# A change to a kernel

A Trainium2 kernel in raw Bass. Each change is traced through the code before it is run; then its result is given, and at the end why.

## The inputs

From the reference program:

~~~python
D_MODEL = 1024
BATCH = 1
SEQ = 1024
DEPTH = 1
HEAD_DIM = 64
MIX_WIDTH = D_MODEL
A_WIDTH = MIX_WIDTH // 2
A_Q_HEADS = A_WIDTH // HEAD_DIM
A_KV_HEADS = A_Q_HEADS // 4
A_GROUP = A_Q_HEADS // A_KV_HEADS
A_KV_WIDTH = A_KV_HEADS * HEAD_DIM
WINDOW = 128
BLOCK = 128
SPAN = BLOCK + 2 * WINDOW
B_WIDTH = MIX_WIDTH - A_WIDTH
B_HEADS = B_WIDTH // (2 * HEAD_DIM)
B_VDIM = 2 * HEAD_DIM
ROPE_THETA = 10000.0
EPS = 1e-6
SCALE = 1.0 / math.sqrt(HEAD_DIM)
NEG = -1e30
IN_SIZES = (A_WIDTH, A_KV_WIDTH, A_KV_WIDTH, A_WIDTH, B_WIDTH, B_WIDTH, B_WIDTH, B_WIDTH)
IN_WIDTH = sum(IN_SIZES)
IN_SPLITS = tuple(int(v) for v in np.cumsum(IN_SIZES)[:-1])
kernel_name = "hymba_swa_sink_diffattn_adaln_encoder"
_drawn_inputs = setup_inputs
def setup_inputs(seed: int = 0) -> dict:
    key = jax.random.key(seed)
    ks = jax.random.split(key, 20)
    f32 = jnp.float32
    nrm = lambda k, shape, s: jax.random.normal(k, shape, f32) * s
    L = DEPTH
    return {
        "x": nrm(ks[0], (BATCH, SEQ, D_MODEL), 1.0),
        "c": nrm(ks[1], (BATCH, D_MODEL), 1.0),
        "positions": (jnp.arange(SEQ, dtype=jnp.int32)[None, :]
                      + jax.random.randint(ks[2], (BATCH, 1), 0, 4096, dtype=jnp.int32)),
        "w_ada": nrm(ks[3], (L, D_MODEL, 3 * D_MODEL), D_MODEL ** -0.5),
        "b_ada": nrm(ks[4], (L, 3 * D_MODEL), 0.02),
        "norm_gain": 1.0 + nrm(ks[5], (L, D_MODEL), 0.05),
        "w_in": nrm(ks[6], (L, D_MODEL, IN_WIDTH), D_MODEL ** -0.5),
        "q_norm_a": 1.0 + nrm(ks[7], (L, HEAD_DIM), 0.05),
        "k_norm_a": 1.0 + nrm(ks[8], (L, HEAD_DIM), 0.05),
        "sink_a": nrm(ks[9], (L, A_Q_HEADS), 0.5),
        "q_norm_b": 1.0 + nrm(ks[10], (L, HEAD_DIM), 0.05),
        "k_norm_b": 1.0 + nrm(ks[11], (L, HEAD_DIM), 0.05),
        "lambda_q1": nrm(ks[12], (L, HEAD_DIM), 0.1),
        "lambda_k1": nrm(ks[13], (L, HEAD_DIM), 0.1),
        "lambda_q2": nrm(ks[14], (L, HEAD_DIM), 0.1),
        "lambda_k2": nrm(ks[15], (L, HEAD_DIM), 0.1),
        "subln_gain": 1.0 + nrm(ks[16], (L, B_VDIM), 0.05),
        "w_out": nrm(ks[17], (L, MIX_WIDTH, D_MODEL), MIX_WIDTH ** -0.5),
    }
def setup_inputs(seed=0):
    import zlib
    import numpy as np
    out = dict(_drawn_inputs(seed))
    spreads = {}
    factors = {'b_ada': 3.169,
     'norm_gain': 3.053,
     'q_norm_a': 8.0,
     'k_norm_a': 8.0,
     'sink_a': 8.0,
     'q_norm_b': 8.0,
     'k_norm_b': 8.0,
     'lambda_q1': 8.0,
     'lambda_k1': 6.333,
     'lambda_q2': 64.0,
     'lambda_k2': 8.0,
     'subln_gain': 3.91}
    for name, (base, spread) in spreads.items():
        noise = np.random.default_rng([zlib.crc32(name.encode()), seed]).standard_normal(out[name].shape)
        drawn = base * np.exp(spread * noise) if base else spread * noise
        out[name] = __import__('jax').numpy.asarray(drawn.astype(out[name].dtype))
    for name, factor in factors.items():
        out[name] = (out[name] * factor).astype(out[name].dtype)
    return out
~~~

## The kernel

This version passes the check below. Parts that the changes do not touch are left out, as marked.

~~~python
import numpy as np
from contextlib import ExitStack
import concourse.bass as bass
from concourse import mybir
F32 = mybir.dt.float32
F32R = mybir.dt.float32r
I32 = mybir.dt.int32
ACT = mybir.ActivationFunctionType
ALU = mybir.AluOpType
AXX = mybir.AxisListType.X
P = 128
S = 1024
D = 1024
HD = 64
NT = S // P
NK = D // P
CW = 512
HB = 4
HA = 8
GA = 2
NFULL = 6
NPROJ = (NFULL + 1) * NT
EPS = 1e-6
LAMBDA_INIT = 0.2
ROPE_THETA = 10000.0
MAGIC = 1.5 * 2.0 ** 23
PI_IN = 3.1415925
MASKED = -2.0 ** 100
def columns(parts):
    at, out = 0, {}
    for name, n in parts:
        out[name] = (at, at + n)
        at += n
    return out, at
PARAMS, N_PARAMS = columns((("gain", 4 * HD), ("gain_swapped", 4 * HD), ("sink", HA), ("subln", 2 * HD),
                            ("lambdas", 4 * HD), ("c", NK), ("b_shift", NK), ("b_scale", NK),
                            ("norm_gain", NK)))
CONSTS, N_CONSTS = columns((("identity", P), ("halves", HD), ("ones", P), ("band", 3 * P), ("inv_freq", HD // 2),
                            ("gain_scale", 4 * HD), ("swap_scale", 4 * HD)))
def two_pi_parts():
    rest, parts = 2 * np.pi, []
    for _ in range(3):
        step = 2.0 ** (np.floor(np.log2(rest)) - 8)
        parts.append(float(np.floor(rest / step) * step))
        rest -= parts[-1]
    return parts + [float(np.float32(rest))]
def hymba_kernel(nc, x, w_ada, w_in, w_kv, w_out, params, positions, b_gate, consts, out, debug=None):
    gates_dram = nc.dram_tensor("gates_dram", [S, D], F32, kind="Internal").ap()
    mem = ExitStack()
    def sb(name, shape, dt=F32):
        return mem.enter_context(nc.sbuf_tensor(name, shape, dt))
    def sem(name):
        return mem.enter_context(nc.semaphore(name))
    def phase_tensors(makers):
        with ExitStack() as scope:
            return [scope.enter_context(nc.sbuf_tensor(n, s, d)) for n, s, d in makers]
    with mem:
        cst = sb("cst", [P, N_CONSTS])
        par = sb("par", [P, N_PARAMS])
        ident_r = sb("ident_r", [P, P], F32R)
        gate_row = sb("gate_row", [P, D])
        small = sb("small", [P, 128])
        kv_a = sb("kv_a", [P, NT, 4 * HD])
        q_a = sb("q_a", [P, NT, HA * HD])
        def const(name):
            return cst[:, CONSTS[name][0]:CONSTS[name][1]]
        def param(name):
            return par[:, PARAMS[name][0]:PARAMS[name][1]]
        first = [("qk_b", [P, 2, NT, CW], F32), ("v_b", [P, NT, CW], F32)]
        (qk_b, v_b, h_hi, h_lo, w_hi, w_lo, w_raw, sq, rot, cos_sin, tab, stat) = phase_tensors(first + [
            ("h_hi", [P, NK, S], F32R), ("h_lo", [P, NK, S], F32R),
            ("w_hi", [P, NK, CW], F32R), ("w_lo", [P, NK, CW], F32R),
            ("w_raw", [P, 4, CW], F32), ("sq", [P, 2, CW], F32), ("rot", [P, 2, CW], F32),
            ("cos_sin", [P, 2, NT, HD // 2], F32), ("tab", [P, 2, NT, HD], F32),
            ("stat", [P, 4, NT, HA], F32)])
        hold, mod_acc = phase_tensors([("hold_qkv", [P, 3, NT, CW], F32), ("mod_acc", [P, 2 * D], F32)])
        (_, y_b, o_tb, prob, q1t, q2t, kt, q_st, k_st, v_hi, v_lo, at_hi, at_lo, bst) = phase_tensors([
            ("hold_qkv2", [P, 3, NT, CW], F32),
            ("y_b", [P, NT, CW], F32), ("o_tb", [P, 2, 2 * P], F32), ("prob", [P, 2, 2, S], F32),
            ("q1t", [P, 2, S], F32R), ("q2t", [P, 2, S], F32R), ("kt", [P, 2, S], F32R),
            ("q_st", [P, NT, 2, 3, HD], F32R), ("k_st", [P, NT, 2, 2, HD], F32R),
            ("v_hi", [P, NT, P], F32R), ("v_lo", [P, NT, P], F32R),
            ("at_hi", [P, NT, 2, 2 * P], F32R), ("at_lo", [P, NT, 2, 2 * P], F32R),
            ("bst", [P, 8, NT], F32)])
        lower = [("wo_hi", [P, NK, D], F32R), ("ka_st", [P, NT, GA, 2, HD], F32R), ("wo_raw", [P, 2, D], F32),
                 ("hold_yb", [P, NT, CW], F32), ("wo_lo", [P, NK, D], F32R)]
        (wo_hi, ka_st, wo_raw, _, wo_lo, prob_a, o_ta, qa_st, va_st, mask, kta, qa1, qa2, pt_hi, pt_lo,
         ast) = phase_tensors(lower + [
            ("prob_a", [P, 4, 3 * P], F32), ("o_ta", [P, GA, 4 * P], F32),
            ("qa_st", [P, HA, 3, HD], F32R), ("va_st", [P, 3, GA, 2, HD], F32R), ("mask", [P, 3 * P], F32R),
            ("kta", [P, GA, S], F32R), ("qa1", [P, 2, HA, P], F32R), ("qa2", [P, 2, HA, P], F32R),
            ("pt_hi", [P, GA, 3, 4 * P], F32R), ("pt_lo", [P, GA, 3, 4 * P], F32R),
            ("ast", [P, 2, 8, HA], F32)])
        (_, _, _, _, _, x_res, gates, y_cat, y_sq, yt_hi, yt_lo, o_out, cst3) = phase_tensors(
            [(n + "_", s, d) for n, s, d in lower] + [
            ("x_res", [P, 3, D], F32), ("gates", [P, 3, D], F32), ("y_cat", [P, 2, D], F32),
            ("y_sq", [P, CW], F32), ("yt_hi", [P, 2, NK, P], F32R), ("yt_lo", [P, 2, NK, P], F32R),
            ("o_out", [P, 2, D], F32), ("cst3", [P, 4, NT, HB], F32)])
        ps = [mem.enter_context(nc.psum_tensor(f"ps{i}", [P, 2, 512], F32)) for i in range(4)]
        acc = [ps[i // 2][:, i % 2, :] for i in range(4)]
        silu_c, scale_a, shift_b = small[:, 0:8], small[:, 8:16], small[:, 16:24]
        x_ssq, x_ms, x_std, x_rstd = (small[:, 24 + 8 * i:32 + 8 * i] for i in range(4))
        ones, neg_lam = small[:, 56:57], small[:, 57:58]
        lam_sum, lam_exp = small[:, 58:60], small[:, 60:62]
        pos_f = small[:, 72:80]
        neg_sink = small[:, 88:96]
        pos_i = small[:, 64:72].bitcast(I32)
        ada = qk_b[:, :, :, :].rearrange("p a t c -> p (a t c)").rearrange("p (s n) -> p s n", s=4)
        x_t = [v_b[:, :, :].rearrange("p t c -> p (t c)").rearrange("p (k s) -> p k s", k=NK // 2),
               q_a[:, :, :].rearrange("p t c -> p (t c)").rearrange("p (k s) -> p k s", k=NK // 2)]
        x_in = kv_a[:, :, :].rearrange("p t c -> p (t c)").rearrange("p (s n) -> p s n", s=2)
        gate_in = v_b[:, :, :].rearrange("p t c -> p (t c)").rearrange("p (s n) -> p s n", s=4)
        ang = sq[:, :, :].rearrange("p a c -> p (a c)")[:, 0:NT * HD // 2]
        ang_n, ang_r = (rot[:, i, 0:NT * HD // 2] for i in range(2))
        ang_c = sq[:, 1, 0:NT * HD // 2]
        load = sem("load")
        ada_in = [sem(f"ada_in{i}") for i in range(4)]
        ada_sum = sem("ada_sum")
        x_loaded = [sem(f"x_loaded{i}") for i in range(2)]
        x_squared, x_mean, x_root = sem("x_squared"), sem("x_mean"), sem("x_root")
        x_recip, x_normed, x_turned, x_kept = sem("x_recip"), sem("x_normed"), sem("x_turned"), sem("x_kept")
        setup_dve, setup_act, trig_step = sem("setup_dve"), sem("setup_act"), sem("trig_step")
# ... lines 123 to 144 left out
        a_qk, a_max, a_neg, a_exp, a_turn, a_hi, a_lo = (sem("a_qk"), sem("a_max"), sem("a_neg"), sem("a_exp"),
                                                         sem("a_turn"), sem("a_hi"), sem("a_lo"))
        a_pv, a_ot, a_back, a_y = sem("a_pv"), sem("a_ot"), sem("a_back"), sem("a_y")
        a_mask = sem("a_mask")
        a_sink, a_sink_exp, a_den = sem("a_sink"), sem("a_sink_exp"), sem("a_den")
# ... lines 150 to 159 left out
        ROPE0 = 2
        BANK0 = 1
        Y0 = 1
        def heads(ap, n):
            return ap.rearrange("p (h d) -> p h d", h=n)
        def wait_apart(name, engine, semaphore, value):
            engine.wait_ge(semaphore, value)
            if not isinstance(value, int):
                engine.sem_inc(carrier[name], 1)
        STEP0 = 6
        def steps(engine, step, after_exponentials):
            for s in range(STEP0):
                step(0, s, True)
            with engine.Fori(0, HB - 1) as h:
                for s in range(STEP0, STEP0 + NT):
                    step(h, s, True)
            for s in range(STEP0, STEP0 + NT):
                step(HB - 1, s, s < NT)
                if s == NT:
                    after_exponentials()
        def tile_steps(engine, step):
            def both(i0):
                for parity in range(2):
                    for s in range(4):
                        step(i0 + parity, parity, s)
            both(0)
            with engine.Fori(1, NT // 2 - 1) as half:
                both(half * 2)
            both(NT - 2)
            for s in range(4):
                step(NT, 0, s)
            step(NT + 1, 1, 0)
        def exists(i):
            return not isinstance(i, int) or 0 <= i < NT
        def n_keys(i):
            return 2 if isinstance(i, int) and i in (0, NT - 1) else 3
        def pair_before(i, s):
            return (i, s - 1) if s else (i - 1, 3)
        def head_q(h):
            return qk_b[:, 0, :, bass.ds(h * P, P)].rearrange("p t (c d) -> p t c d", c=2)
        def head_k(h):
            return qk_b[:, 1, :, bass.ds(h * P, P)].rearrange("p t (c d) -> p t c d", c=2)
        block = mem.enter_context(nc.Block())
        @block.sync
        def _(sp):
            sp.dma_start(par[:, :], params).then_inc(load, 16)
            sp.dma_start(cst[:, :], consts).then_inc(load, 16)
            sp.dma_start(pos_i, positions).then_inc(load, 16)
            for k in range(NK):
                if k >= 4:
                    sp.wait_ge(ada_sum, k - 3)
                sp.dma_start(ada[:, k % 4, :], w_ada[k * P:(k + 1) * P, 0:2 * D]).then_inc(ada_in[k % 4], 16)
                if k >= 2:
                    sp.wait_ge(x_turned, k - 1)
                sp.dma_start(x_in[:, k % 2, :], x[k * P:(k + 1) * P, :]).then_inc(x_loaded[k % 2], 16)
                if k < 4:
                    sp.dma_start(w_raw[:, k, :], w_in[k, :, :]).then_inc(w_loaded[k], 16)
            with sp.Fori(0, NFULL - 1) as ci:
                for k in range(4, 4 + NK):
                    sp.wait_ge(w_ready, ci * NK + k - 3)
                    sp.dma_start(w_raw[:, k % 4:k % 4 + 1, :],
                                 w_in[bass.ds(ci * NK + k, 1), :, :].rearrange("o p n -> p o n")
                                 ).then_inc(w_loaded[k % 4], 16)
# ... lines 223 to 229 left out
            for k in range(NK):
                if k >= 2:
                    sp.wait_ge(wo_split, 2 * (k - 1))
                sp.dma_start(wo_raw[:, k % 2, :], w_out[k * P:(k + 1) * P, :]).then_inc(wo_in[k % 2], 16)
            sp.wait_ge(a_y, NT)
            sp.dma_start(o_out[:, 0, :], b_gate.broadcast_to([P, D])).then_inc(bg_in, 16)
# ... lines 236 to 246 left out
        def _(pool):
# ... lines 248 to 261 left out
            def tables(g, m0):
                wait_apart("pool", pool, rope_done, ROPE0 + m0)
                gain = heads(param("gain"), 4)[:, bass.ds(g, 1), :].rearrange("p o (e d) -> p o e d", e=2)
                swap = heads(param("gain_swapped"), 4)[:, bass.ds(g, 1), :].rearrange("p o (e d) -> p o e d", e=2)
                for i, w in enumerate((gain, swap)):
                    for e in range(2):
                        dst = tab[:, i, :, :].rearrange("p t (e d) -> p t e d", e=2)[:, :, e, :]
                        pool.tensor_tensor(dst, cos_sin[:, i, :, :],
                                           w[:, :, e, :].broadcast_to([P, NT, HD // 2]),
                                           ALU.mult).then_inc(table_done, 1)
            def norm_chunk(ci, g, place, n_heads):
                tables(g, g * NT)
                wait_apart("pool", pool, table_done, 4 * g + 4)
                for t in range(NT):
                    wait_apart("pool", pool, bank_free[t % 4], 2 * ci + t // 4 + 1 + BANK0)
                    rope(place(t), n_heads, t, g * NT + t)
# ... lines 278 to 288 left out
            for k in range(NK):
                if k >= 4:
                    pool.wait_ge(gate_sum, k - 3)
                pool.dma_start(gate_in[:, k % 4, :], w_ada[k * P:(k + 1) * P, 2 * D:3 * D]
                               ).then_inc(gate_loaded[k % 4], 16)
            norm_chunk(5, 2, lambda t: q_a[:, t, :], HA)
            norm_chunk(6, 3, lambda t: kv_a[:, t, 0:2 * HD], GA)
            wait_apart("pool", pool, rope_done, ROPE0 + 4 * NT)
            for b in range(4):
# ... lines 298 to 300 left out
            def hi(dst, src, done):
                one = ones
                while len(one.shape) < len(src.shape):
                    one = one.unsqueeze(1)
                pool.tensor_tensor(dst, src, one.broadcast_to(list(src.shape)), ALU.mult).then_inc(done, 1)
            def lo(dst, src, high, done):
                pool.tensor_tensor(dst, src, high.bitcast(F32), ALU.subtract).then_inc(done, 1)
            def stage_high(h, c):
                if c == 0:
                    wait_apart("pool", pool, b_set, 6 * h)
                hi(q_st[:, :, c, 0, :], head_q(h)[:, :, c, :], b_stage)
                hi(q_st[:, :, c, 2, :], head_q(h)[:, :, c, :], b_stage)
                hi(k_st[:, :, c, 0, :], head_k(h)[:, :, c, :], b_stage)
            def stage_low(h):
                wait_apart("pool", pool, b_stage, 10 * h - 4)
                for c in range(2):
                    lo(q_st[:, :, c, 1, :], head_q(h)[:, :, c, :], q_st[:, :, c, 0, :], b_stage)
                    lo(k_st[:, :, c, 1, :], head_k(h)[:, :, c, :], k_st[:, :, c, 0, :], b_stage)
            def stage_v(h, half):
                r = slice(4 * half, 4 * half + 4)
                v = v_b[:, r, bass.ds(h * P, P)]
                hi(v_hi[:, r, :], v, b_v)
                wait_apart("pool", pool, b_v, 4 * h + 2 * half + 1)
                lo(v_lo[:, r, :], v, v_hi[:, r, :], b_v)
            def combine(h, s):
                wait_apart("pool", pool, b_small, 2 * (NT * h + s) + 2)
                pool.tensor_tensor(prob[:, 0, 1, :], prob[:, 0, 1, :],
                                   bst[:, 6, s % NT:s % NT + 1].broadcast_to([P, S]), ALU.mult
                                   ).then_inc(b_scaled, 1)
                wait_apart("pool", pool, b_scaled, 4 * h + s // 2 + 1)
                pool.tensor_tensor(prob[:, 0, 0, :], prob[:, 0, 0, :], prob[:, 0, 1, :], ALU.add
                                   ).then_inc(b_attn[0], 1)
            def between(h, more):
                combine(h, 6)
                combine(h, 8)
# ... lines 336 to 339 left out
                stage_v(h + 1, 1)
                if more:
                    stage_high(h + 2, 0)
                combine(h, 12)
                if more:
                    stage_high(h + 2, 1)
                    stage_low(h + 2)
# ... lines 347 to 356 left out
            between(HB - 2, False)
            ka = kv_a[:, :, 0:2 * HD].rearrange("p t (g d) -> p t g d", g=GA)
            for g in range(GA):
                hi(ka_st[:, :, g, 0, :], ka[:, :, g, :], a_kst)
            pool.wait_ge(a_kst, 2)
            for g in range(GA):
                lo(ka_st[:, :, g, 1, :], ka[:, :, g, :], ka_st[:, :, g, 0, :], a_kst)
            combine(HB - 1, 6)
            def stage_qa(i):
                if i >= 1:
                    pool.wait_ge(a_qset, 4 * i)
                else:
                    pool.wait_ge(b_set, 6 * HB)
                q = heads(q_a[:, i, :], HA)
                hi(qa_st[:, :, 0, :], q, a_qst)
                hi(qa_st[:, :, 2, :], q, a_qst)
                pool.wait_ge(a_qst, 3 * i + 1)
                lo(qa_st[:, :, 1, :], q, qa_st[:, :, 0, :], a_qst)
            def stage_va(i, g):
                if i >= 1:
                    pool.wait_ge(a_pv, 2 * i - 1 + g)
                k0 = max(i - 1, 0)
                v = kv_a[:, k0:k0 + n_keys(i), 2 * HD + g * HD:2 * HD + (g + 1) * HD]
                hi(va_st[:, 0:n_keys(i), g, 0, :], v, a_vst)
                pool.wait_ge(a_vst, 4 * i + 2 * g + 1)
                lo(va_st[:, 0:n_keys(i), g, 1, :], v, va_st[:, 0:n_keys(i), g, 0, :], a_vst)
            def split_wo(k):
                pool.wait_ge(wo_in[k % 2], 16 * (k // 2 + 1))
                hi(wo_hi[:, k, :], wo_raw[:, k % 2, :], wo_split)
                pool.wait_ge(wo_split, 2 * k + 1)
                lo(wo_lo[:, k, :], wo_raw[:, k % 2, :], wo_hi[:, k, :], wo_split)
            stage_qa(0)
            pool.tensor_tensor(mask[:, :], const("band"), ones.broadcast_to([P, 3 * P]), ALU.mult).then_inc(a_mask, 1)
            stage_va(0, 0)
            stage_va(0, 1)
# ... lines 392 to 403 left out
            def squares(t):
                if t >= 1:
                    pool.wait_ge(c_ssq, 2 * t - 1)
                yb = y_b[:, t, :]
                pool.tensor_tensor(y_sq[:, :], yb, yb, ALU.mult).then_inc(c_sq, 1)
# ... lines 409 to 422 left out
            def residual(t):
                s = t % 2
                pool.wait_ge(c_scaled, t + 1)
                pool.tensor_tensor(o_out[:, s, :], o_out[:, s, :], x_res[:, t % 3, :], ALU.add).then_inc(c_out, 1)
# ... lines 427 to 438 left out
        def _(act):
# ... lines 440 to 444 left out
            def split_w(k):
                act.wait_ge(w_loaded[k % 4], 16 * (k // 4 + 1))
                act.activation(w_hi[:, k, :], w_raw[:, k % 4, :], ACT.Copy).then_inc(w_hi_done, 1)
            act.wait_ge(setup_act, 3)
            for k in range(NK):
# ... lines 450 to 459 left out
                for half in range(2):
                    act.activation(x_t[half][:, :, k * P:(k + 1) * P], ps[2 + k % 2][:, half, :].rearrange(
                        "p (k s) -> p k s", k=4), ACT.Copy).then_inc(x_kept, 1)
            for k in range(4, NK):
                split_w(k)
# ... lines 465 to 471 left out
            def refill(ci, n):
                for k in range(NK):
                    if k < NK - 1:
                        act.wait_ge(w_slot_free, (NK - 1) * ci + k + 1)
                    else:
                        act.wait_ge(proj_done, NT * ci + NT)
                    act.wait_ge(w_loaded[k % 4], 32 * ci + 16 * (k // 4) + 48)
                    act.activation(w_hi[:, k, 0:n], w_raw[:, k % 4, 0:n], ACT.Copy).then_inc(w_hi_done, 1)
            def norm_tile(ci, t, m, n):
                act.wait_ge(proj_done, NT * ci + t + 1)
                act.wait_ge(rope_done, m + t + 1)
                act.activation(sq[:, t % 2, 0:n], acc[t % 4][:, 0:n], ACT.Square).then_inc(squared, 1)
                act.wait_ge(ssq_done, 2 * (m + t) + 2)
                act.activation(stat[:, 2, t, 0:n // HD], stat[:, 1, t, 0:n // HD], ACT.Sqrt).then_inc(std_done, 1)
            def copy_tile(ci, t):
                act.wait_ge(proj_done, NT * ci + t + 1)
                act.activation(v_b[:, t, :], acc[t % 4], ACT.Copy).then_inc(bank_free[t % 4], 1)
            def gate_tile(ci, t):
                act.wait_ge(proj_done, NT * ci + t + 1)
                act.wait_ge(gate_stored[t % 2], (ci - 3) * (16 * NT // 2) + 16 * (t // 2) + 16)
                act.activation(sq[:, t % 2, :], acc[t % 4], ACT.Silu).then_inc(bank_free[t % 4], 1)
                act.wait_ge(bank_free[t % 4], 2 * ci + t // 4 + 1 + BANK0)
                act.dma_start(gates_dram[t * P:(t + 1) * P, bass.ds((ci - 3) * CW, CW)], sq[:, t % 2, :]
                              ).then_inc(gate_stored[t % 2], 16)
# ... lines 496 to 522 left out
            for place, src in ((0, 0), (2, 0)):
                act.activation(q_st[:, :, :, place, :], head_q(0), ACT.Copy).then_inc(b_first_hi, 1)
                if place == 0:
                    act.activation(k_st[:, :, :, 0, :], head_k(0), ACT.Copy).then_inc(b_first_hi, 1)
            def set_copy(h, n):
                act.wait_ge(b_set, 6 * h + n + 1)
                act.activation((q1t, q2t, kt)[n % 3][:, n // 3, :],
                               ps[n % 2][:, :, :].rearrange("p a c -> p (a c)"), ACT.Copy).then_inc(b_set_act, 1)
            for n in (0, 2, 4):
                set_copy(0, n)
            def o_copy(h, s, new):
                if s % 2 == 1 and s >= 5 and (new or s < NT + 5):
                    m = (s - 5) // 2
                    act.wait_ge(b_pv, 4 * h + m + 1)
                    act.activation(o_tb[:, m % 2, :], ps[3][:, 0, (m % 2) * 2 * P:(m % 2 + 1) * 2 * P], ACT.Copy
                                   ).then_inc(b_ot, 1)
            def step(h, s, new):
                g = NT * h + s
                if s >= 2 and (new or s < NT + 2):
                    act.wait_ge(b_turn, g - 1)
                    act.activation(at_hi[:, :, (s - 2) // 2 % 2, (s % 2) * P:(s % 2 + 1) * P],
                                   ps[2][:, :, :].rearrange("p a (k s) -> p (a k) s", k=4), ACT.Copy
                                   ).then_inc(b_hi, 1)
                if not new:
                    o_copy(h, s, new)
                    return
                for c in range(2):
                    act.wait_ge(b_max, 2 * g + c + 1)
                    act.activation(prob[:, s % 2, c, :], ps[c][:, :, :].rearrange("p a c -> p (a c)"), ACT.Exp,
                                   bias=bst[:, c, s % NT:s % NT + 1],
                                   accum_out=bst[:, 2 + c, s % NT:s % NT + 1]).then_inc(b_exp, 1)
                if s == NT - 1 and not (isinstance(h, int) and h == HB - 1):
                    for n in (0, 2, 4):
                        set_copy(h + 1, n)
                o_copy(h, s, new)
            def keys_a():
                act.wait_ge(a_kset, 1)
                act.activation(kta[:, 0, :], ps[0][:, :, :].rearrange("p a c -> p (a c)"), ACT.Copy
                               ).then_inc(a_kt_act, 1)
            steps(act, step, keys_a)
            def q_copy(i, parity, half):
                act.wait_ge(a_qset, 4 * i + 2 * half + 1)
                act.activation(qa1[:, parity, 4 * half:4 * half + 4, :].rearrange("p h s -> p (h s)"),
                               ps[3][:, 1, :], ACT.Copy).then_inc(a_qt_act, 1)
            def step_a(i, parity, s):
                n = 4 * i + s
                bi, bs = pair_before(i, s)
                if exists(bi):
                    nk = n_keys(bi)
                    act.wait_ge(a_turn, n)
                    act.activation(pt_hi[:, bs // 2, 0:nk, (bs % 2) * 2 * P:(bs % 2 + 1) * 2 * P].rearrange(
                        "p k (h s) -> p h k s", h=2), ps[2][:, :, 0:nk * P].rearrange("p h (k s) -> p h k s", k=nk),
                        ACT.Copy).then_inc(a_hi, 1)
                if exists(i):
                    nk = n_keys(i)
                    act.wait_ge(a_neg, n + 1)
                    for hh in range(2):
                        act.activation(prob_a[:, 2 * (s % 2) + hh, 0:nk * P], ps[s % 2][:, hh, 0:nk * P], ACT.Exp,
                                       bias=ast[:, parity, 1, 2 * s + hh:2 * s + hh + 1],
                                       accum_out=ast[:, parity, 2, 2 * s + hh:2 * s + hh + 1]).then_inc(a_exp, 1)
                if s % 2 == 0 and exists(i - 1):
                    act.wait_ge(a_pv, 2 * i - 1 + s // 2)
                    act.activation(o_ta[:, s // 2, :], ps[3][:, 0, :], ACT.Copy).then_inc(a_ot, 1)
                if s % 2 == 0 and exists(i) and exists(i + 1):
                    q_copy(i + 1, 1 - parity, s // 2)
                if s == 3 and exists(i):
                    act.wait_ge(a_sink, i + 1)
                    act.activation(ast[:, parity, 4, :], ast[:, parity, 3, :], ACT.Exp).then_inc(a_sink_exp, 1)
            q_copy(0, 0, 0)
            q_copy(0, 0, 1)
            tile_steps(act, step_a)
            def root(t):
                act.wait_ge(c_ssq, 2 * t + 2)
                act.activation(cst3[:, 2, t, :], cst3[:, 1, t, :], ACT.Sqrt).then_inc(c_std, 1)
            def y_hi(t):
                act.wait_ge(c_turn, t + 1)
                act.activation(yt_hi[:, t % 2, :, :].rearrange("p k s -> p (k s)"),
                               ps[2][:, :, :].rearrange("p a c -> p (a c)"), ACT.Copy).then_inc(c_hi, 1)
            for t in range(NT):
                root(t)
                y_hi(t)
        @block.vector
        def _(dve):
            dve.memset(ones, 1.0).then_inc(setup_dve, 1)
            dve.wait_ge(load, 48)
            dve.tensor_tensor(param("gain"), param("gain"), const("gain_scale"), ALU.mult).then_inc(setup_dve, 1)
            dve.tensor_tensor(param("gain_swapped"), param("gain_swapped"), const("swap_scale"), ALU.mult
                              ).then_inc(setup_dve, 1)
            n_trig = [0]
            def link(instruction):
                n_trig[0] += 1
                instruction.then_inc(trig_step, 1)
                dve.wait_ge(trig_step, n_trig[0])
            link(dve.tensor_copy(ident_r[:, :], const("identity")))
            link(dve.tensor_copy(pos_f, pos_i))
            link(dve.tensor_tensor(ang.rearrange("p (t d) -> p t d", t=NT),
                                   pos_f.unsqueeze(2).broadcast_to([P, NT, HD // 2]),
                                   const("inv_freq").unsqueeze(1).broadcast_to([P, NT, HD // 2]), ALU.mult))
            for place, turn in ((ang_r, 0.0), (ang_c, 0.25)):
                link(dve.tensor_scalar(ang_n, ang, 1.0 / (2 * np.pi), turn, ALU.mult, ALU.add))
# ... lines 623 to 630 left out
            def low_w(k):
                dve.wait_ge(w_hi_done, k + 1)
                dve.tensor_tensor(w_lo[:, k, :], w_raw[:, k % 4, :], w_hi[:, k, :].bitcast(F32), ALU.subtract
                                  ).then_inc(w_ready, 1)
# ... lines 635 to 672 left out
            def refill(ci, n):
                for k in range(NK):
                    dve.wait_ge(w_hi_done, NK * ci + k + NK + 1)
                    dve.tensor_tensor(w_lo[:, k, 0:n], w_raw[:, k % 4, 0:n], w_hi[:, k, 0:n].bitcast(F32),
                                      ALU.subtract).then_inc(w_ready, 1)
# ... lines 678 to 693 left out
            def norm_chunk(ci, m, place, n, next_n):
                for t in range(NT - 1):
                    norm_tile(ci, t, m, place(t), n)
                if next_n:
                    refill(ci, next_n)
                norm_tile(ci, NT - 1, m, place(NT - 1), n)
# ... lines 700 to 728 left out
            def set_copy(h, n):
                dve.wait_ge(b_set, 6 * h + n + 1)
                dve.tensor_copy((q1t, q2t, kt)[n % 3][:, n // 3, :],
                                ps[n % 2][:, :, :].rearrange("p a c -> p (a c)")).then_inc(b_set_dve, 1)
            for n in (1, 3, 5):
                set_copy(0, n)
            def write_y(h, s):
                if s % 2 == 1 and s >= 7:
                    m = (s - 7) // 2
                    dve.wait_ge(b_back, 4 * h + m + 1)
                    dve.tensor_tensor(y_b[:, 2 * (m % 4):2 * (m % 4) + 2, bass.ds((h + m // 4) * P, P)],
                                      ps[3][:, 1, (m % 2) * 2 * P:(m % 2 + 1) * 2 * P].rearrange(
                                          "p (t d) -> p t d", t=2),
                                      bst[:, 4, 2 * (m % 4):2 * (m % 4) + 2].unsqueeze(2).broadcast_to([P, 2, P]),
                                      ALU.mult).then_inc(b_y, 1)
            def step(h, s, new):
                g = NT * h + s
                j = s % NT
                if new:
                    for c in range(2):
                        dve.wait_ge(b_qk, 2 * g + c + 1)
                        dve.tensor_reduce(bst[:, c, j:j + 1], ps[c][:, :, :].rearrange("p a c -> p (a c)"), AXX,
                                          ALU.max, negate=True).then_inc(b_max, 1)
                if s >= 2 and (new or s < NT + 2):
                    dve.wait_ge(b_hi, g - 1)
                    place = slice((s % 2) * P, (s % 2 + 1) * P)
                    dve.tensor_tensor(at_lo[:, :, (s - 2) // 2 % 2, place],
                                      ps[2][:, :, :].rearrange("p a (k s) -> p (a k) s", k=4),
                                      at_hi[:, :, (s - 2) // 2 % 2, place].bitcast(F32), ALU.subtract
                                      ).then_inc(b_lo, 1)
                write_y(h, s)
                if not new:
                    return
                if s == NT - 1 and not (isinstance(h, int) and h == HB - 1):
                    for n in (1, 3, 5):
                        set_copy(h + 1, n)
                dve.wait_ge(b_exp, 2 * g + 2)
                dve.reciprocal(bst[:, 4:6, j:j + 1], bst[:, 2:4, j:j + 1]).then_inc(b_small, 1)
                dve.wait_ge(b_small, 2 * g + 1)
                dve.scalar_tensor_tensor(bst[:, 6, j:j + 1], bst[:, 2, j:j + 1], bst[:, 5, j:j + 1], neg_lam,
                                         ALU.mult, ALU.mult).then_inc(b_small, 1)
                if s % 2 == 1:
                    dve.wait_ge(b_small, 2 * g + 2)
                    dve.scalar_tensor_tensor(prob[:, 1, 0, :], prob[:, 1, 1, :], bst[:, 6, j:j + 1],
                                             prob[:, 1, 0, :], ALU.mult, ALU.add).then_inc(b_attn[1], 1)
            def keys_a():
                dve.wait_ge(a_kset, 2)
                dve.tensor_copy(kta[:, 1, :], ps[1][:, :, :].rearrange("p a c -> p (a c)")).then_inc(a_kt_dve, 1)
            steps(dve, step, keys_a)
            def q_copy(i, parity, half):
                dve.wait_ge(a_qset, 4 * i + 2 * half + 2)
                dve.tensor_copy(qa2[:, parity, 4 * half:4 * half + 4, :].rearrange("p h s -> p (h s)"),
                                ps[3][:, 1, :]).then_inc(a_qt_dve, 1)
            def step_a(i, parity, s):
                n = 4 * i + s
                bi, bs = pair_before(i, s)
                if exists(i):
                    nk = n_keys(i)
                    pair = slice(2 * s, 2 * s + 2)
                    dve.wait_ge(a_qk, n + 1)
                    dve.tensor_reduce(ast[:, parity, 0, pair], ps[s % 2][:, :, 0:nk * P], AXX, ALU.max, negate=True
                                      ).then_inc(a_max, 1)
                    dve.wait_ge(a_max, n + 1)
                    dve.tensor_tensor(ast[:, parity, 1, pair], ast[:, parity, 0, pair], neg_sink[:, pair], ALU.min
                                      ).then_inc(a_neg, 1)
                if s == 3 and exists(i):
                    dve.wait_ge(a_neg, n + 1)
                    dve.tensor_tensor(ast[:, parity, 3, :], ast[:, parity, 1, :], param("sink"), ALU.add
                                      ).then_inc(a_sink, 1)
                if s == 0 and exists(i - 2):
                    dve.wait_ge(a_back, i - 1)
                    dve.wait_ge(a_den, 2 * i - 2)
                    dve.tensor_tensor(heads(q_a[:, bass.ds(i - 2, 1), :].rearrange("p o c -> p (o c)"), HA),
                                      heads(ps[3][:, 1, :], HA),
                                      ast[:, parity, 6, :].unsqueeze(2).broadcast_to([P, HA, HD]), ALU.mult
                                      ).then_inc(a_y, 1)
                if exists(bi):
                    nk = n_keys(bi)
                    place = pt_hi[:, bs // 2, 0:nk, (bs % 2) * 2 * P:(bs % 2 + 1) * 2 * P]
                    low = pt_lo[:, bs // 2, 0:nk, (bs % 2) * 2 * P:(bs % 2 + 1) * 2 * P]
                    dve.wait_ge(a_hi, n)
                    dve.tensor_tensor(low.rearrange("p k (h s) -> p h k s", h=2),
                                      ps[2][:, :, 0:nk * P].rearrange("p h (k s) -> p h k s", k=nk),
                                      place.rearrange("p k (h s) -> p h k s", h=2).bitcast(F32), ALU.subtract
                                      ).then_inc(a_lo, 1)
                if s == 0 and exists(i - 1):
                    dve.wait_ge(a_sink_exp, i)
                    dve.tensor_tensor(ast[:, 1 - parity, 5, :], ast[:, 1 - parity, 4, :], ast[:, 1 - parity, 2, :],
                                      ALU.add).then_inc(a_den, 1)
                    dve.wait_ge(a_den, 2 * i - 1)
                    dve.reciprocal(ast[:, 1 - parity, 6, :], ast[:, 1 - parity, 5, :]).then_inc(a_den, 1)
                if s in (1, 2) and exists(i) and exists(i + 1):
                    q_copy(i + 1, 1 - parity, s - 1)
            q_copy(0, 0, 0)
            q_copy(0, 0, 1)
            tile_steps(dve, step_a)
            dve.wait_ge(gate_mm, 1)
            dve.wait_ge(bg_in, 16)
            dve.wait_ge(a_den, 2 * NT)
            dve.tensor_tensor(gate_row[:, :], ps[1][:, :, :].rearrange("p a c -> p (a c)"),
                              o_out[:, 0, :], ALU.add).then_inc(gate_done, 1)
            def statistics(t):
                dve.wait_ge(c_sq, t + 1)
                dve.tensor_reduce(cst3[:, 0, t, :], heads(y_sq[:, :], HB), AXX, ALU.add).then_inc(c_ssq, 1)
                dve.wait_ge(c_ssq, 2 * t + 1)
                dve.tensor_scalar(cst3[:, 1, t, :], cst3[:, 0, t, :], 1.0 / (2 * HD), EPS, ALU.mult, ALU.add
                                  ).then_inc(c_ssq, 1)
                dve.wait_ge(c_std, t + 1)
                dve.reciprocal(cst3[:, 3, t, :], cst3[:, 2, t, :]).then_inc(c_rstd, 1)
                dve.wait_ge(c_rstd, t + 1)
                dve.tensor_tensor(heads(y_b[:, t, :], HB), heads(y_b[:, t, :], HB),
                                  cst3[:, 3, t, :].unsqueeze(2).broadcast_to([P, HB, 2 * HD]), ALU.mult
                                  ).then_inc(c_norm, 1)
            def y_low(t):
                dve.wait_ge(c_hi, t + 1)
                dve.tensor_tensor(yt_lo[:, t % 2, :, :].rearrange("p k s -> p (k s)"),
                                  ps[2][:, :, :].rearrange("p a c -> p (a c)"),
                                  yt_hi[:, t % 2, :, :].rearrange("p k s -> p (k s)").bitcast(F32), ALU.subtract
                                  ).then_inc(c_lo, 1)
            def scaled(t):
                dve.wait_ge(c_mm, t + 1)
                if t >= 2:
                    dve.wait_ge(stored[t % 2], 16 * (t // 2))
                dve.tensor_tensor(o_out[:, t % 2, :], ps[t % 2][:, :, :].rearrange("p a c -> p (a c)"),
                                  gate_row[:, :], ALU.mult).then_inc(c_scaled, 1)
# ... lines 854 to 862 left out
        def _(pe):
            ident = const("identity")
            pe.wait_ge(load, 48)
            pe.wait_ge(setup_dve, 4)
# ... lines 867 to 931 left out
            def turn(h, j):
                pe.wait_ge(b_attn[j % 2], 4 * h + j // 2 + 1)
                if not (isinstance(h, int) and h == 0 and j == 0):
                    pe.wait_ge(b_lo, NT * h + j)
                for k in range(NT):
                    last = pe.transpose(ps[2][:, k // 4, (k % 4) * P:(k % 4 + 1) * P],
                                        prob[:, j % 2, 0, k * P:(k + 1) * P], ident)
                last.then_inc(b_turn, 1)
# ... lines 940 to 954 left out
            def back(h, m):
                pe.wait_ge(b_ot, 4 * h + m + 1)
                pe.wait_ge(b_y, 4 * h + m + Y0)
                for t in range(2):
                    last = pe.transpose(ps[3][:, 1, (2 * (m % 2) + t) * P:(2 * (m % 2) + t + 1) * P],
                                        o_tb[:, m % 2, t * P:(t + 1) * P], ident)
                last.then_inc(b_back, 1)
            def step(h, s, new):
                change = s == NT - 1
                more = new and not (isinstance(h, int) and h == HB - 1 and change)
                head, j = (h + 1, s + 1 - NT) if s + 1 >= NT else (h, s + 1)
                if more and not change:
                    scores(head, j, 0)
                if more and change:
                    sets(head, (0, 1))
                if s >= 1 and (new or s < NT + 1):
                    turn(h, s - 1)
                if more and change:
                    sets(head, (2, 3, 4, 5))
                    scores(head, 0, 0)
                    scores(head, 0, 1)
                if more and not change:
                    scores(head, j, 1)
                if s >= 6 and s % 2 == 0:
                    back(h, (s - 6) // 2)
                if s >= 3 and (new or s < NT + 3):
                    pv(h, (s - 3) // 2, (s - 3) % 2)
# ... lines 982 to 984 left out
            def keys_a():
                pe.wait_ge(a_kst, 4)
                pe.wait_ge(b_exp, 2 * NT * HB)
                for g in range(GA):
                    for t in range(NT):
                        last = pe.transpose(ps[g][:, t // 4, (t % 4) * P:(t % 4 + 1) * P].bitcast(F32R),
                                            ka_st[:, t, g, :, :].rearrange("p a d -> p (a d)"), ident_r[:, :])
                    last.then_inc(a_kset, 1)
            steps(pe, step, keys_a)
            def q_unit(i, u):
                if u == 0:
                    pe.wait_ge(a_qst, 3 * i + 3)
                    if isinstance(i, int) and i == 0:
                        pe.wait_ge(b_y, 4 * HB + Y0)
                    elif isinstance(i, int) and i < 3:
                        pe.wait_ge(a_qt_dve, 2 * i)
                    else:
                        pe.wait_ge(a_y, i - 2)
                elif u % 2 == 1:
                    pe.wait_ge(a_qt_act, 2 * i + u // 2 + 1)
                else:
                    pe.wait_ge(a_qt_dve, 2 * i + u // 2)
                for hh in range(4):
                    last = pe.transpose(ps[3][:, 1, hh * P:(hh + 1) * P].bitcast(F32R),
                                        qa_st[:, 4 * (u // 2) + hh, u % 2:u % 2 + 2, :].rearrange("p a d -> p (a d)"),
                                        ident_r[:, :])
                last.then_inc(a_qset, 1)
            def scores_a(i, parity, s):
                if s % 2 == 0:
                    pe.wait_ge(a_qt_act, 2 * i + s // 2 + 1)
                    pe.wait_ge(a_qt_dve, 2 * i + s // 2 + 1)
                if not (isinstance(i, int) and i == 0 and s < 2):
                    pe.wait_ge(a_exp, 2 * (4 * i + s) - 2)
                nk = n_keys(i)
                first = isinstance(i, int) and i == 0
                for hh in range(2):
                    o = ps[s % 2][:, hh, 0:nk * P]
                    keys = kta[:, s // 2, bass.ds(0 if first else (i - 1) * P, nk * P)]
                    pe.matmul(o, qa1[:, parity, 2 * s + hh, :], keys, start=True, stop=False)
                    pe.matmul(o, qa2[:, parity, 2 * s + hh, :], keys, start=False, stop=False)
                    last = pe.matmul(o, ident_r[:, :], mask[:, P if first else 0:(P if first else 0) + nk * P],
                                     start=False, stop=True)
                last.then_inc(a_qk, 1)
            def turn_a(i, s):
                n = 4 * i + s
                pe.wait_ge(a_exp, 2 * n + 2)
                if not (isinstance(i, int) and n == 0):
                    pe.wait_ge(a_lo, n)
                for hh in range(2):
                    for k in range(n_keys(i)):
                        last = pe.transpose(ps[2][:, hh, k * P:(k + 1) * P],
                                            prob_a[:, 2 * (s % 2) + hh, k * P:(k + 1) * P], ident)
                last.then_inc(a_turn, 1)
            def pv_a(i, g):
                pe.wait_ge(a_lo, 4 * i + 2 * g + 2)
                pe.wait_ge(a_vst, 4 * i + 2 * g + 2)
                if not (isinstance(i, int) and i == 0 and g == 0):
                    pe.wait_ge(a_ot, 2 * i + g)
                nk = n_keys(i)
                for k in range(nk):
                    v = va_st[:, k, g, :, :].rearrange("p a d -> p (a d)")
                    pe.matmul(ps[3][:, 0, :], v, pt_hi[:, g, k, :], start=(k == 0), stop=False)
                    last = pe.matmul(ps[3][:, 0, :], v, pt_lo[:, g, k, :], start=False, stop=(k == nk - 1))
                last.then_inc(a_pv, 1)
            def back_a(i):
                pe.wait_ge(a_ot, 2 * i + 2)
                if exists(i + 2):
                    pe.wait_ge(a_qt_dve, 2 * i + 6)
                else:
                    pe.wait_ge(a_y, i)
                for n in range(2 * 4):
                    last = pe.matmul(ps[3][:, 1, n * HD:(n + 1) * HD],
                                     o_ta[:, n // 4, (n % 4) * P:(n % 4 + 1) * P], const("halves"),
                                     start=True, stop=True)
                last.then_inc(a_back, 1)
            def step_a(i, parity, s):
                bi, bs = pair_before(i, s)
                more = exists(i) and exists(i + 1)
                if exists(bi):
                    turn_a(bi, bs)
                if s == 2 and more:
                    q_unit(i + 1, 2)
                if s < 3 and exists(i):
                    scores_a(i, parity, s + 1)
                elif s == 3 and more:
                    scores_a(i + 1, 1 - parity, 0)
                if s == 3 and exists(i):
                    pv_a(i, 0)
                if s == 1 and exists(i - 1):
                    pv_a(i - 1, 1)
                if s == 3 and exists(i - 1):
                    back_a(i - 1)
                if s < 3 and more:
                    q_unit(i + 1, (0, 1, 3)[s])
            for u in range(4):
                q_unit(0, u)
            pe.wait_ge(a_kt_act, 1)
            pe.wait_ge(a_kt_dve, 1)
            pe.wait_ge(a_mask, 1)
            scores_a(0, 0, 0)
            tile_steps(pe, step_a)
            for half in range(2):
                last = pe.matmul(ps[1][:, half, :], const("ones"), gate_row[:, half * 512:(half + 1) * 512],
                                 start=True, stop=True)
            last.then_inc(gate_mm, 1)
            def turn_y(t):
                pe.wait_ge(c_cat, 2 * t + 2)
                if t >= 1:
                    pe.wait_ge(c_lo, t)
                for k in range(NK):
                    last = pe.transpose(ps[2][:, k // 4, (k % 4) * P:(k % 4 + 1) * P],
                                        y_cat[:, t % 2, k * P:(k + 1) * P], ident)
                last.then_inc(c_turn, 1)
            pe.wait_ge(wo_split, 2 * NK)
            pe.wait_ge(a_y, NT)
            turn_y(0)
            for t in range(NT):
                pe.wait_ge(c_lo, t + 1)
                if t >= 2:
                    pe.wait_ge(c_scaled, t - 1)
                elif t == 1:
                    pe.wait_ge(gate_done, 1)
                for half in range(2):
                    o = ps[t % 2][:, half, :]
                    w = slice(half * 512, (half + 1) * 512)
                    for k in range(NK):
                        pe.matmul(o, yt_hi[:, t % 2, k, :], wo_hi[:, k, w], start=(k == 0), stop=False)
                        pe.matmul(o, yt_hi[:, t % 2, k, :], wo_lo[:, k, w], start=False, stop=False)
                        last = pe.matmul(o, yt_lo[:, t % 2, k, :], wo_hi[:, k, w], start=False, stop=(k == NK - 1))
                    if half == 0 and t + 1 < NT:
                        turn_y(t + 1)
                last.then_inc(c_mm, 1)
    return nc
def constants():
    c = np.zeros((P, N_CONSTS), np.float32)
    def put(name, value):
        c[:, CONSTS[name][0]:CONSTS[name][1]] = value
    put("identity", np.eye(P))
    put("halves", np.concatenate([np.eye(HD)] * 2))
    put("ones", 1.0)
    q, k = np.arange(P)[:, None], np.arange(P)[None, :]
# ... lines 1126 to 1132 left out
    sign = np.tile(np.repeat(np.float32([-1.0, 1.0]), HD // 2), 4)
    put("swap_scale", scale * sign)
    return c
def kernel(x, c, positions, w_ada, b_ada, norm_gain, w_in, q_norm_a, k_norm_a, sink_a, q_norm_b, k_norm_b,
# ... lines 1137 to 1139 left out
    def a(v):
        return np.ascontiguousarray(np.asarray(v))
# ... lines 1142 to 1144 left out
    def rows(v):
        return np.broadcast_to(v.reshape(1, -1), (P, v.size))
    def cols(v):
        return v.reshape(NK, P).T
# ... lines 1149 to 1161 left out
    args = [nc.dram_tensor(f"in_{n}", v.shape, mybir.dt.from_np(v.dtype), kind="ExternalInput").ap()
            for n, v in arrays.items()]
    out = nc.dram_tensor("out", (S, D), F32, kind="ExternalOutput").ap()
# ... lines 1165 to 1168 left out
~~~

## The check

Each version is built for the chip and then run in the instruction-level simulator with its race detector on. The run must end, and the outputs must be finite and agree with the reference within bounds. A version can fail by a data race, a semaphore race, a deadlock, NaN or inf, wrong values, a read of memory that it has not written, or a refusal by the build. The simulator fills memory that was never written with NaN and refuses most reads of bytes that still belong to an earlier tile.

## Change 1, to the kernel above

~~~diff
--- before.py
+++ after.py
@@ -86,7 +86,7 @@
                  ("hold_yb", [P, NT, CW], F32), ("wo_lo", [P, NK, D], F32R)]
         (wo_hi, ka_st, wo_raw, _, wo_lo, prob_a, o_ta, qa_st, va_st, mask, kta, qa1, qa2, pt_hi, pt_lo,
          ast) = phase_tensors(lower + [
-            ("prob_a", [P, 4, 3 * P], F32), ("o_ta", [P, GA, 4 * P], F32),
+            ("prob_a", [P, 4, 3 * P], F32), ("o_ta", [P, 2, GA, 4 * P], F32),
             ("qa_st", [P, HA, 3, HD], F32R), ("va_st", [P, 3, GA, 2, HD], F32R), ("mask", [P, 3 * P], F32R),
             ("kta", [P, GA, S], F32R), ("qa1", [P, 2, HA, P], F32R), ("qa2", [P, 2, HA, P], F32R),
             ("pt_hi", [P, GA, 3, 4 * P], F32R), ("pt_lo", [P, GA, 3, 4 * P], F32R),
@@ -188,7 +188,8 @@
             both(NT - 2)
             for s in range(4):
                 step(NT, 0, s)
-            step(NT + 1, 1, 0)
+            for s in range(2):
+                step(NT + 1, 1, s)
         def exists(i):
             return not isinstance(i, int) or 0 <= i < NT
         def n_keys(i):
@@ -582,9 +583,9 @@
                                        accum_out=ast[:, parity, 2, 2 * s + hh:2 * s + hh + 1]).then_inc(a_exp, 1)
                 if s % 2 == 0 and exists(i - 1):
                     act.wait_ge(a_pv, 2 * i - 1 + s // 2)
-                    act.activation(o_ta[:, s // 2, :], ps[3][:, 0, :], ACT.Copy).then_inc(a_ot, 1)
-                if s % 2 == 0 and exists(i) and exists(i + 1):
-                    q_copy(i + 1, 1 - parity, s // 2)
+                    act.activation(o_ta[:, 1 - parity, s // 2, :], ps[3][:, 0, :], ACT.Copy).then_inc(a_ot, 1)
+                if s in (1, 2) and exists(i) and exists(i + 1):
+                    q_copy(i + 1, 1 - parity, s - 1)
                 if s == 3 and exists(i):
                     act.wait_ge(a_sink, i + 1)
                     act.activation(ast[:, parity, 4, :], ast[:, parity, 3, :], ACT.Exp).then_inc(a_sink_exp, 1)
@@ -795,7 +796,7 @@
                     dve.wait_ge(a_neg, n + 1)
                     dve.tensor_tensor(ast[:, parity, 3, :], ast[:, parity, 1, :], param("sink"), ALU.add
                                       ).then_inc(a_sink, 1)
-                if s == 0 and exists(i - 2):
+                if s == 1 and exists(i - 2):
                     dve.wait_ge(a_back, i - 1)
                     dve.wait_ge(a_den, 2 * i - 2)
                     dve.tensor_tensor(heads(q_a[:, bass.ds(i - 2, 1), :].rearrange("p o c -> p (o c)"), HA),
@@ -817,8 +818,8 @@
                                       ALU.add).then_inc(a_den, 1)
                     dve.wait_ge(a_den, 2 * i - 1)
                     dve.reciprocal(ast[:, 1 - parity, 6, :], ast[:, 1 - parity, 5, :]).then_inc(a_den, 1)
-                if s in (1, 2) and exists(i) and exists(i + 1):
-                    q_copy(i + 1, 1 - parity, s - 1)
+                if s in (2, 3) and exists(i) and exists(i + 1):
+                    q_copy(i + 1, 1 - parity, s - 2)
             q_copy(0, 0, 0)
             q_copy(0, 0, 1)
             tile_steps(dve, step_a)
@@ -1046,7 +1047,7 @@
                     pe.matmul(ps[3][:, 0, :], v, pt_hi[:, g, k, :], start=(k == 0), stop=False)
                     last = pe.matmul(ps[3][:, 0, :], v, pt_lo[:, g, k, :], start=False, stop=(k == nk - 1))
                 last.then_inc(a_pv, 1)
-            def back_a(i):
+            def back_a(i, parity):
                 pe.wait_ge(a_ot, 2 * i + 2)
                 if exists(i + 2):
                     pe.wait_ge(a_qt_dve, 2 * i + 6)
@@ -1054,7 +1055,7 @@
                     pe.wait_ge(a_y, i)
                 for n in range(2 * 4):
                     last = pe.matmul(ps[3][:, 1, n * HD:(n + 1) * HD],
-                                     o_ta[:, n // 4, (n % 4) * P:(n % 4 + 1) * P], const("halves"),
+                                     o_ta[:, parity, n // 4, (n % 4) * P:(n % 4 + 1) * P], const("halves"),
                                      start=True, stop=True)
                 last.then_inc(a_back, 1)
             def step_a(i, parity, s):
@@ -1063,7 +1064,7 @@
                 if exists(bi):
                     turn_a(bi, bs)
                 if s == 2 and more:
-                    q_unit(i + 1, 2)
+                    q_unit(i + 1, 1)
                 if s < 3 and exists(i):
                     scores_a(i, parity, s + 1)
                 elif s == 3 and more:
@@ -1072,10 +1073,10 @@
                     pv_a(i, 0)
                 if s == 1 and exists(i - 1):
                     pv_a(i - 1, 1)
-                if s == 3 and exists(i - 1):
-                    back_a(i - 1)
-                if s < 3 and more:
-                    q_unit(i + 1, (0, 1, 3)[s])
+                if s == 0 and exists(i - 2):
+                    back_a(i - 2, parity)
+                if s > 0 and more:
+                    q_unit(i + 1, (0, 0, 2, 3)[s])
             for u in range(4):
                 q_unit(0, u)
             pe.wait_ge(a_kt_act, 1)
~~~

### Trace

**1. The hunks.**
- `o_ta` goes from `[P, GA, 4 * P]` to `[P, 2, GA, 4 * P]`, so 4096 to 8192 B a partition.
- `tile_steps` ends with `step(NT + 1, 1, s)` for s = 0, 1.
- ACT: `o_ta` is written at `1 - parity` (a_pv, a_ot). q_copy moves from s = 0, 2 to s = 1, 2 (ps[3] bank 1, a_qt_act).
- DVE: the y write moves from s = 0 to s = 1 (a_back, a_den, a_y). q_copy moves to s = 2, 3 (a_qt_dve).
- PE: `back_a` takes a parity and moves from step i+1, s = 3 to step i+2, s = 0. The q units 0, 1, 2, 3 now stand at s = 1, 2, 2, 3 (a_qset, ps[3] bank 1).

**2. q units, PE against both copiers.** In step i, unit 0 comes last in s = 1, unit 1 precedes the scores of s = 2, unit 2 follows them, and unit 3 ends s = 3. ACT copies units 0 and 2 in s = 1, 2; DVE copies units 1 and 3 in s = 2, 3. For i = 0, `scores_a(1, 1, 0)` needs a_qt_act 3 and a_qt_dve 3; units 0 and 1 of tile 1 were issued before it. Bank 1 passes ACT, DVE, ACT, DVE under the `u % 2` waits. That handover closes.

**3. Does unit 0 overwrite a back result?** In step 2, `back_a(0, 0)` runs at s = 0 and `q_unit(3, 0)` at s = 1 waits a_y 1, which DVE gives in step 2, s = 1. Before it DVE needs a_qk 10 and a_back 1, both from PE's s = 0. In step 5, unit 0 of tile 6 waits a_y 4, from y(3) in the same step. No cycle. Tiles 1 and 2 wait a_qt_dve 2 and 4, with no back before them.

**4. back_a and the tail.** `back_a(0)` waits a_ot 2 (ACT step 1, s = 2) and a_qt_dve 6 (DVE step 1, s = 3, after unit 3 of tile 2). `back_a(5)` in step 7 waits a_qt_dve 16. `back_a(6)` in step 8 waits a_y 6, and `back_a(7)` in step 9 waits a_y 7, given by step 8, s = 1. Step (9, 1, 1) writes y(7), so a_y reaches 8. ACT and PE do nothing there. The old tail would have lost that write; the added trip supplies it.

**5. Parities.** ACT in step i' writes `1 - parity`, the parity of tile i'-1. PE in step i reads `parity`, that of i-2. For tile 7, step 8 writes slot 1 and step 9 reads slot 1. The denominators of tile i-2 in `ast[:, parity, 6, :]` are next rewritten in step i+1, s = 0, after the y write. Bank 0 of ps[3] keeps its a_pv/a_ot handover.

**6. Pool.** stage_qa(i) waits a_qset 4i, and unit 3 now follows pv_a(·, 0) in s = 3. The loop that orders stage_qa against stage_va is left out, so no claim is made on it.

**7. Space.** Persistent: 4992 + 3744 + 512 + 4096 + 512 + 8192 + 16384 = 38432 B. The local-attention phase: lower = 98304; prob_a 6144, o_ta 8192, qa_st 6144, va_st 3072, mask 1536, kta 8192, qa1 8192, qa2 8192, pt_hi 12288, pt_lo 12288, ast 512, ending at 173056. The sum is 211488. The Trainium skill (SBUF) leaves about 208 KiB a partition on trn2, so about 1,300 B stay free.

**8. Which addresses moved?** `phase_tensors` restarts every phase at the same base, so all tensors after `o_ta` slide 4096 B over the differential-attention phase. Offsets from 38432:
- q_st 108544–120832, k_st 120832–129024, v_hi 129024–133120, v_lo to 137216, at_hi to 153600, at_lo to 169984.
- Before: qa_st from 108544, kta 119296–127488.
- After: qa_st 112640–118784, va_st to 121856, mask to 123392, kta 123392–131584, qa1 to 139776.

qa_st, va_st and mask lie in q_st/k_st and follow pool's `b_set, 6 * HB` wait. qa1 and qa2 lie over v and at, but their first units wait `b_y, 4 * HB + Y0`. kta needs a closer look.

**9. Is v_hi dead when kta is written?** `kta[:, 1, :]` now occupies 127488–131584, so its last 2560 B cover v_hi key tiles 0 to 4. DVE writes it in `keys_a`, right after step(HB-1, 8), behind only `dve.wait_ge(a_kset, 2)`. PE increments a_kset after `pe.wait_ge(a_kst, 4)`, the b_exp wait and the ka_st transposes. PE then still runs step(3, 9) and step(3, 10), where `if s >= 3 and (new or s < NT + 3): pv(h, (s - 3) // 2, (s - 3) % 2)` calls pv(3, 3, 0) and pv(3, 3, 1). These are the products of v with the attention of query tiles 6 and 7. stage_v fills v_hi for head 3 earlier and nothing refills it. Before the change kta ended at 127488, inside k_st, dead after the last sets.

**10. Race or ordered overwrite?** The pv body is left out. Its need for at_lo of j = 7 is visible: DVE produces that in step s = 9 (`b_hi, g - 1`), after its own kta copy. A pv that waits for that b_lo is ordered behind the overwrite. pv(3, 2, 1) at s = 8 precedes the a_kset transposes on PE, and the Trainium skill (TensorE) has matmuls complete in program order. So the last pair reads normalised keys as high parts of v, in order and finite. Only if part 0 of pv used at_hi alone could its read be unordered with the DVE write.

**11. Does the damage reach the output?** pv(3, 3, ·) feeds o_copy with m = 3, back(3, 3) and write_y into y_b tiles 6 and 7, head 3. Those rows go through the norm, gate and w_out. Keys, scaled by gains near 8, replace values in five of eight key tiles, far beyond rounding. `kta` itself stays intact for scores_a.

**12. Later phase.** Gates slot 0 (110592–114688) now overlaps o_ta parity 1; those loads are in left-out lines. The printed o_out load waits `a_y, NT`.

**13. Weighing.** The rescheduled semaphores hold wherever they are printed. The deciding fault is the shifted kta over v_hi while the last pv pair of head 3 is still to run. With the overwrite ordered through b_lo, the forecast is finite wrong values in the last two query tiles; a reported data race is the nearest alternative.

Verdict before the run: it gives wrong values (chance of passing: 4 in 100).

### Result

The version read memory that it had not written, or went out of bounds.

~~~text
RuntimeError: Attempt to read data for sbuf tensor v_hi (id: 36) accessed memory that's potentially conflicting with
  - kta (line 56, 
~~~

## Trying a fix

Step 9 found it: the refused read is of `v_hi`, and the named conflict, `kta`, is the tensor that the larger `o_ta` slid 4096 B onto it. The message is cut after "line 56,". A separate odd slot behind `ast` restores every printed offset.

~~~diff
--- before.py
+++ after.py
@@ -86,10 +86,10 @@
                  ("hold_yb", [P, NT, CW], F32), ("wo_lo", [P, NK, D], F32R)]
         (wo_hi, ka_st, wo_raw, _, wo_lo, prob_a, o_ta, qa_st, va_st, mask, kta, qa1, qa2, pt_hi, pt_lo,
-         ast) = phase_tensors(lower + [
-            ("prob_a", [P, 4, 3 * P], F32), ("o_ta", [P, 2, GA, 4 * P], F32),
+         ast, o_ta_odd) = phase_tensors(lower + [
+            ("prob_a", [P, 4, 3 * P], F32), ("o_ta", [P, GA, 4 * P], F32),
             ("qa_st", [P, HA, 3, HD], F32R), ("va_st", [P, 3, GA, 2, HD], F32R), ("mask", [P, 3 * P], F32R),
             ("kta", [P, GA, S], F32R), ("qa1", [P, 2, HA, P], F32R), ("qa2", [P, 2, HA, P], F32R),
             ("pt_hi", [P, GA, 3, 4 * P], F32R), ("pt_lo", [P, GA, 3, 4 * P], F32R),
-            ("ast", [P, 2, 8, HA], F32)])
+            ("ast", [P, 2, 8, HA], F32), ("o_ta_odd", [P, GA, 4 * P], F32)])
         (_, _, _, _, _, x_res, gates, y_cat, y_sq, yt_hi, yt_lo, o_out, cst3) = phase_tensors(
             [(n + "_", s, d) for n, s, d in lower] + [
@@ -584,5 +584,6 @@
                 if s % 2 == 0 and exists(i - 1):
                     act.wait_ge(a_pv, 2 * i - 1 + s // 2)
-                    act.activation(o_ta[:, 1 - parity, s // 2, :], ps[3][:, 0, :], ACT.Copy).then_inc(a_ot, 1)
+                    act.activation((o_ta, o_ta_odd)[1 - parity][:, s // 2, :], ps[3][:, 0, :], ACT.Copy
+                                   ).then_inc(a_ot, 1)
                 if s in (1, 2) and exists(i) and exists(i + 1):
                     q_copy(i + 1, 1 - parity, s - 1)
@@ -1056,5 +1057,6 @@
                 for n in range(2 * 4):
                     last = pe.matmul(ps[3][:, 1, n * HD:(n + 1) * HD],
-                                     o_ta[:, parity, n // 4, (n % 4) * P:(n % 4 + 1) * P], const("halves"),
+                                     (o_ta, o_ta_odd)[parity][:, n // 4, (n % 4) * P:(n % 4 + 1) * P],
+                                     const("halves"),
                                      start=True, stop=True)
                 last.then_inc(a_back, 1)
~~~

`kta` returns to 119296–127488, below `v_hi`. `o_ta_odd` takes 168960–173056, over the end of `at_lo` and `bst`; its first write, in step 2, follows `a_pv` and thus the last pair of head 3. The total stays 211488 B. Both slots remain, so the later back still has its buffer. The remaining risk is a left-out load guard or the left-out pool order, with unit 3 now behind `pv_a(i, 0)`. Chance of passing: 85 in 100.

The patched version passed the check.

The run confirms that the shifted addresses were the fault; the patched version was not run on a chip. The patch cures it by placement alone and adds no wait. Both slots, the later `back_a` and the moved q units stay, so it gives up nothing of the change. The forecast's worry over load guards and pool order guessed at left-out lines; the check met no failure there.

## Why change 1 failed

The deciding rule is the stated check on reads of bytes that another tile has taken. Before the change, tensor placement protected the last pair's values, not a wait: the key copy ended in staging already dead. A chip would be harmed (not run, and inferred, since the body of `pv` is left out): DVE makes the low attention part of query tile 7 after its own key copy, so a later product that needs that part would take keys for values.

The trace in hindsight. Steps 8 and 9 found the real cause, with offsets, 2560 B and five key tiles that all recount correctly. The forecast went wrong in steps 10 and 13; step 11 traces the path to `y_b` correctly, but the run stopped before that damage could count.

Step 10 asked only whether the overwrite is ordered or racing, and step 13 concluded "With the overwrite ordered through b_lo, the forecast is finite wrong values". That assumed that the simulator would return the new bytes as ordinary data. The stated check says that it "refuses most reads of bytes that still belong to an earlier tile", and lists a read of memory that the version has not written as a failure apart from wrong values. The two tensors come from two `phase_tensors` calls laid over one base, so the matmul's read through the old name `v_hi` falls under that check and ends the run before any output is compared.

The printed `pv` calls after `keys_a`, joined with that sentence, pointed to the refused read. The space total, parity and handover steps recount correctly, and the patched version passed with that schedule and that total unchanged.

To carry over. When a tensor grows in one of several phases laid over the same base, recompute the offset of every tensor after it and compare each early write with accesses still due from the earlier phase, and each late access with the early writes of the next phase. Under this check, most reads of an old name after a new one has taken its bytes are refused, even where semaphores order the two.
